# A change to a kernel

A Trainium2 kernel in raw Bass. Each change is traced through the code before it is run; then its result is given, and at the end why.

## The inputs

From the reference program:

~~~python
D_MODEL = 1024
BATCH = 1
SEQ = 512
DEPTH = 2
N_META = 16
EPS = 1e-6
NEG_INF = -1e30
N_A_LAYERS = DEPTH // 2
N_B_LAYERS = DEPTH - N_A_LAYERS
SSM_EXPAND = 2
D_INNER = SSM_EXPAND * D_MODEL
SSM_HEADDIM = 64
SSM_HEADS = D_INNER // SSM_HEADDIM
SSM_GROUPS = 8
SSM_HPG = SSM_HEADS // SSM_GROUPS
SSM_STATE = 128
SSM_CONV = 4
SSM_CHUNK = 256
CONV_DIM = D_INNER + 2 * SSM_GROUPS * SSM_STATE
IN_PROJ_DIM = D_INNER + CONV_DIM + SSM_HEADS
DIFF_HEADS = 8
DIFF_HEAD_DIM = D_MODEL // DIFF_HEADS // 2
DIFF_VDIM = 2 * DIFF_HEAD_DIM
Q_BLOCK = 128
REL_BUCKETS = 32
REL_MAX_DIST = 128
FFN_HIDDEN = (((8 * D_MODEL + 2) // 3) + 255) // 256 * 256
kernel_name = "yoco_mamba2_diffattn_hybrid"
~~~

The reference program's inputs, by name, type and shape:

~~~text
x: float32 [1, 512, 1024]
meta_tokens: float32 [16, 1024]
norm_w: float32 [2, 2, 1024]
ssm_in_w: float32 [1, 1024, 6176]
ssm_conv_w: float32 [1, 4, 4096]
ssm_conv_b: float32 [1, 4096]
ssm_dt_bias: float32 [1, 32]
ssm_a_log: float32 [1, 32]
ssm_d: float32 [1, 32]
ssm_norm_w: float32 [1, 2048]
ssm_out_w: float32 [1, 2048, 1024]
kv_norm_w: float32 [1024]
w_kv: float32 [1024, 2048]
w_q: float32 [1, 1024, 1024]
lam_q1: float32 [1, 64]
lam_k1: float32 [1, 64]
lam_q2: float32 [1, 64]
lam_k2: float32 [1, 64]
subln_w: float32 [1, 128]
w_o: float32 [1, 1024, 1024]
rel_bias: float32 [32, 8]
ffn_w_gu: float32 [2, 1024, 5632]
ffn_w_down: float32 [2, 2816, 1024]
final_norm_w: float32 [1024]
~~~

## The kernel

This version passes the check below. Parts that the changes do not touch are left out, as marked.

~~~python
import math
from contextlib import ExitStack
import numpy as np
import concourse.bass as bass
from concourse import mybir
F32 = mybir.dt.float32
F32R = mybir.dt.float32r
ALU = mybir.AluOpType
ACT = mybir.ActivationFunctionType
P = 128
D = 1024
KT = D // P
META, SEQ = 16, 512
T = META + SEQ
H2 = T // 2
G, HPG = 8, 4
HEADS = G * HPG
TAPS = 4
FT = 22
AH = 8
EARLY = 6
EPS = 1e-6
LAMBDA_INIT = 0.8 - 0.6 * math.exp(-0.3 * 1)
# ... lines 24 to 26 left out
NR, RW = 6, T // 6
DIST = [T - 1 - m for m in range(T - 1 + P)]
ND = len(DIST)
U_IN, N_IN = 1, 1
U_OUT1, N_OUT1 = U_IN + 6 * G, N_IN + 6 * G
# ... lines 32 to 40 left out
C_NORM = 0
C_SSMN = C_NORM + 48
C_DSKIP = C_SSMN + 16
C_CONV = C_DSKIP + 16
C_SUBLN = C_CONV + 4 * G * 5
C_DTB = C_SUBLN + 1
C_ALOG = C_DTB + 1
C_LAM = C_ALOG + 1
C_REL = C_LAM + 4
C_EPS = C_REL + AH
C_ZERO = C_EPS + 2
NPAR = C_ZERO + 1
K_ONES, K_ID, K_MASK, K_HOT = 0, P, 2 * P, 3 * P
K_POS = K_HOT + ND
NCON = K_POS + ND
# ... lines 56 to 58 left out
def ge(eng, sem, value):
    import inspect
    ln=inspect.currentframe().f_back.f_lineno
    if isinstance(value,int): v0=value; kind='s'
    else: v0=FV[id(value)][1]; kind='r'
    LOG.setdefault(ln,set()).add((kind,v0))
    if isinstance(value, int) and value <= 0:
        return
    eng.wait_ge(sem, value)
def at(i, n=1):
    return slice(i, i + n) if isinstance(i, int) else bass.ds(i, n)
def build(nc, w_all, x_t, par_d, con_d, out_d):
    ctx = ExitStack()
    with ctx:
        base = (nc.sbuf_base + 63) // 64 * 64
        top = nc.sbuf_usable_end
        def place(name, shape, dt, off):
            size = 4 * int(np.prod(shape[1:]))
            assert base + off + size <= top, (name, base + off + size - top)
            return nc.alloc_sbuf_tensor_at(name, shape, dt, offset=base + off), off + (size + 31) // 32 * 32
        def sem(name):
            return ctx.enter_context(nc.semaphore(name))
        o = 0
        uh, o = place("uh", [P, KT, T], F32R, o)
        ul, o = place("ul", [P, KT, T], F32R, o)
# ... lines 84 to 93 left out
        rb, o = place("rb", [P, T], F32, o)
        diag, o = place("diag", [RW, NR, RW], F32, o)
        sd, o = place("sd", [RW, 8], F32, o)
        rc, o = place("rc", [RW, 8], F32, o)
        par, o = place("par", [P, NPAR], F32, o)
        con, o = place("con", [P, 3 * P], F32, o)
        lam, o = place("lam", [P, 8], F32, o)
# ... lines 101 to 105 left out
        ident = con[:, K_ID:K_ID + P]
        mask = con[:, K_MASK:K_MASK + P]
        cv, _ = place("cv", [P, 2, 4, T], F32, oh)
        part, _ = place("part", [P, KT, T], F32, 0)
        o = phase
        yh, o = place("yh", [P, 2 * G, T], F32R, o)
        yl0 = o
        yl, o = place("yl", [P, 2 * G, T], F32R, o)
# ... lines 114 to 119 stand in the diff
        zs, o = place("zs", [P, 2, 2, T], F32, o)
        ybuf, o = place("ybuf", [P, 2, T], F32, o)
        y2, o = place("y2", [P, 2, T], F32, o)
        bc, o = place("bc", [P, 2, 2, HPG, P], F32, o)
        Lm, o = place("Lm", [P, 2, HPG, P], F32, o)
        Cs, o = place("Cs", [P, 2, HPG, P], F32, o)
# ... lines 126 to 147 left out
        bias, o = place("bias", [P, 2, T], F32, o)
# ... lines 149 to 154 left out
        acc = [ctx.enter_context(nc.psum_tensor(f"acc{p}", [P, 2, 512], F32)) for p in range(2)]
        psAY = ctx.enter_context(nc.psum_tensor("psAY", [P, 2, 512], F32))
        psA, psY = psAY[:, 0, :], psAY[:, 1, :]
        psS = ctx.enter_context(nc.psum_tensor("psS", [P, 512], F32))
        psF = ctx.enter_context(nc.psum_tensor("psF", [P, 512], F32))
        scr = nc.dram_tensor("scr_acs", [2, HEADS, T], F32, kind="Internal").ap()
        scr_b = nc.dram_tensor("scr_bias", [AH, P * ND], F32, kind="Internal").ap()
        raw_in = [sem(f"raw_in{s}") for s in range(3)]
        hi_ready = sem("hi_ready")
# ... lines 164 to 183 stand in the diff
        xst_done, cs_done, scan_done, stmp_done, st_done, yadd_done = (
            sem("xst_done"), sem("cs_done"), sem("scan_done"), sem("stmp_done"), sem("st_done"), sem("yadd_done"))
        y2_done, f_sq, f_stat, f_sd, f_rc, f_diag, f_bc, f_rb, f_yn, f_hi, f_lo = (
            sem("y2_done"), sem("f_sq"), sem("f_stat"), sem("f_sd"), sem("f_rc"), sem("f_diag"), sem("f_bc"),
            sem("f_rb"), sem("f_yn"), sem("f_hi"), sem("f_lo"))
        part_in = sem("part_in")
        k_hi, k_lo = sem("k_hi"), sem("k_lo")
        bias_in = [sem("bias_in0"), sem("bias_in1")]
        v_t, v_tok, s_mm, s_max, p_exp, p_rec, p_lam, p_half, p_comb = (
            sem("v_t"), sem("v_tok"), sem("s_mm"), sem("s_max"), sem("p_exp"), sem("p_rec"), sem("p_lam"),
            sem("p_half"), sem("p_comb"))
        p_t, p_tc, o_mm, o_out, o2_mm = sem("p_t"), sem("p_tc"), sem("o_mm"), sem("o_out"), sem("o2_mm")
        h_sq, h_stat, h_sd, h_rc, h_diag, h_bc, h_rb, h_on, h_hi, h_lo = (
            sem("h_sq"), sem("h_stat"), sem("h_sd"), sem("h_rc"), sem("h_diag"), sem("h_bc"), sem("h_rb"),
            sem("h_on"), sem("h_hi"), sem("h_lo"))
        silu_done, hid_done, hid_hi, hid_lo = sem("silu_done"), sem("hid_done"), sem("hid_hi"), sem("hid_lo")
        out_f, stored = sem("out_f"), sem("stored")
        block = ctx.enter_context(nc.Block())
        class Idx:
            def __init__(self, first, rate=0, turn=0):
                self.first, self.rate, self.turn = first, rate, turn
            def __add__(self, k):
                return Idx(self.first + k, self.rate, self.turn)
            def mul(self, k, plus=0):
                if not self.rate: return self.first*k+plus
                r = self.turn * (self.rate * k) + (self.first * k + plus)
                FV[id(r)]=(r,self.first*k+plus)
                return r
            @property
            def v(self):
                return self.mul(1)
            def times(self, k, plus=0):
                return Idx(self.first * k + plus, self.rate * k, self.turn)
            def div(self, m):
                assert self.rate % m == 0
                return Idx(self.first // m, self.rate // m, self.turn)
        def load_unit(e, u):
            s = u.first % 3
            ge(e, lo_ready, (u + -2).v)
            e.dma_start(raw[s][:].rearrange("p k c -> p (k c)"),
                        w_all[at(u.v)].rearrange("a p f -> p (a f)")).then_inc(raw_in[s], 16)
        def split_hi(e, u):
            s = u.first % 3
            ge(e, raw_in[s], u.div(3).mul(16, 16))
            ge(e, unit_done, (u + -2).v)
            e.activation(wh[s][:], raw[s][:], ACT.Copy).then_inc(hi_ready, 1)
# ... lines 230 to 233 left out
        def look_ahead(e, split, u):
            if u.rate or u.first + 3 < UNITS:
                split(e, u + 3)
        def multiply(e, u, n, xh, xl, k0=0, ks=KT, first=True, last=True, slices=None, moving=None):
            s, a = u.first % 3, acc[n.first % 2]
            for k in (range(ks) if slices is None else slices):
                if k == 0:
                    ge(e, lo_ready, (u + 1).v)
                    if first:
                        ge(e, acc_free[n.first % 2], n.div(2).v)
                if moving:
                    ge(e, moving[0], moving[1] + k + 1)
                for i, (wt, mv) in enumerate(((wh, xh), (wh, xl), (wl, xh))):
                    for half in range(2):
                        mm = e.matmul(a[:, half, 0:H2], wt[s][:, k, :], mv[:, k0 + k, H2 * half:H2 * half + H2],
                                      start=(first and k == 0 and i == 0), stop=(last and k == ks - 1 and i == 2))
                if k == ks - 1:
                    mm.then_inc(unit_done, 1)
        def halves(t):
            return t.rearrange("p (a b) -> p a b", a=2)
        def taken(e, n):
            ge(e, acc_free[n.first % 2], n.div(2).mul(1, 1))
        def acc_of(n):
            return acc[n.first % 2][:, :, 0:H2]
        def free(ins, n):
            ins.then_inc(acc_free[n.first % 2], 1)
# ... lines 260 to 265 left out
        def on_diagonal(e, sd_sem, rc_sem, dg_sem, count):
            ge(e, sd_sem, count)
            e.reciprocal(rc[0:RW, 0:NR], sd[0:RW, 0:NR]).then_inc(rc_sem, 1)
            ge(e, rc_sem, count)
            e.tensor_tensor(diag[:], ident[0:RW, 0:RW].unsqueeze(1).broadcast_to((RW, NR, RW)),
                            rc[0:RW, 0:NR].unsqueeze(2).broadcast_to((RW, NR, RW)), ALU.mult).then_inc(dg_sem, 1)
        def spread(e, half, psum):
            return e.matmul(psum[:, 0:H2], ones[0:RW, :], diag[:, 3 * half:3 * half + 3, :], start=True, stop=True)
        def norm_stats_pe(e, i):
            ge(e, ssq_done, KT * (i + 1))
            stats(e, ssq[:].unsqueeze(1), 1).then_inc(n_stat, 1)
        def norm_spread_pe(e, i):
            ge(e, n_diag, i + 1)
            spread(e, 0, psA)
            spread(e, 1, psY).then_inc(n_bc, 1)
        def norm_act(e, i):
            ge(e, n_stat, i + 1)
# ... lines 283 to 290 stand in the diff
                ge(e, n_stat, i + 1)
                e.memset(ssq[:], 0.0).then_inc(ssq_zero, 1)
        def square(e, idx, slot, tile):
            ge(e, ssq_done, (idx + -1).v)
            e.activation(sqt[:, slot, :], tile, ACT.Square).then_inc(sq_done, 1)
        def add_squares(e, idx, slot):
            ge(e, sq_done, (idx + 1).v)
            ge(e, ssq_done, idx.v)
            e.tensor_tensor(ssq[:], ssq[:], sqt[:, slot, :], ALU.add).then_inc(ssq_done, 1)
        def residual_act(e, n, m, slot, i, w):
            taken(e, n)
            square(e, m + KT * i, slot, h[:, at(m.v), :].rearrange("p a t -> p (a t)"))
            if w is not None:
                e.activation(uh[:, at(m.v), :].rearrange("p a t -> p (a t)"),
                             h[:, at(m.v), :].rearrange("p a t -> p (a t)"), ACT.Identity,
                             scale=par[:, at((m + C_NORM + 8 * w).v)]).then_inc(u_hi, 1)
        def residual_dve(e, n, done, m, slot, i, w, base):
# ... lines 308 to 312 left out
            if w is not None:
                ge(e, u_hi, (m + KT * i + 1).v)
                e.scalar_tensor_tensor(out=ul[:, at(m.v), :].rearrange("p a t -> p (a t)"), in0=row,
                                       scalar=par[:, at((m + C_NORM + 8 * w).v)],
                                       in1=uh[:, at(m.v), :].rearrange("p a t -> p (a t)").bitcast(F32),
                                       op0=ALU.mult, op1=ALU.subtract).then_inc(u_lo, 1)
# ... lines 319 to 321 left out
                    tile(e, Idx(3 * q, 6, i), Idx(q, 2, i), q)
            for q in range(2):
                tile(e, Idx(18 + 3 * q), Idx(6 + q), q)
        def pair_turns(e, pair):
            with e.Fori(0, 7) as i:
                for q in range(3):
# ... lines 328 to 341 stand in the diff
                    load_unit(sp, Idx(3 + s, 3, i))
            for u in range(3 + 3 * turns, UNITS):
                load_unit(sp, Idx(u))
            for q in range(4):
                ge(sp, out_f, 2 * q + 2)
                sp.dma_start(out_d[:, 2 * q:2 * q + 2, :], h[:, 2 * q:2 * q + 2, META:T]).then_inc(stored, 16)
            sp.wait_ge(stored, 64)
        def u_in(k, j):
            return k.times(6, U_IN + j)
        def n_in(k, j):
            return k.times(6, N_IN + j)
# ... lines 353 to 362 left out
        def out1(k, j):
            m = 6 * (k.first - 8) + j
            return m if m < KT else None
        S_X, S_E, S_S, S_Q, S_P, S_DT, S_ACS, S_DEC, S_DA, S_EXP = range(10)
# ... lines 367 to 375 left out
        def pe_chunk_out(e, g, gp, c):
# ... lines 377 to 384 left out
            for r in range(HPG):
                dst = psY[64 * (r % 2):64 * (r % 2) + 64, P * (r // 2):P * (r // 2) + q]
                mm = e.matmul(dst, xdt[0:q, b, 64 * r:64 * r + 64], Lm[0:q, b, r, 0:q], start=True, stop=(c == 0))
                if c:
                    mm = e.matmul(dst, state[:, 64 * r:64 * r + 64], Cs[:, b, r, 0:q], start=False, stop=True)
            if c < NC - 1:
                mm = e.matmul(psS[:, 0:HPG * 64], Btok[0:q, b, :], xst[0:q, b, :], start=True, stop=True)
            mm.then_inc(scan_done, 1)
# ... lines 393 to 401 stand in the diff
                    multiply(e, Idx(U_OUT1 + m), Idx(N_OUT1 + m), yh, yl)
                if fin and j == 2:
                    ge(e, f_sq, f.mul(1, 1))
                    stats(e, sqt, 2).then_inc(f_stat, 1)
                if fin and j in (3, 4):
                    ge(e, f_diag, f.mul(1, 1))
                    if j == 4:
                        ge(e, f_rb, f.mul(2, 1))
                    spread(e, j - 3, psF).then_inc(f_bc, 1)
# ... lines 411 to 413 left out
                    pe_chunk_out(e, g, gp, j - 1)
            if k.rate == 0 and k.first == 0:
                ge(e, dt_a, 7)
                ge(e, dt_v, 21)
                for c, (t0, q) in enumerate(CH):
                    for i, src in enumerate((S_ACS, S_DT, S_DEC)):
# ... lines 420 to 425 stand in the diff
                if units == "in":
                    u, n = u_in(k, j), n_in(k, j)
                    if 1 <= j <= 4:
# ... lines 429 to 451 stand in the diff
                    e.activation(Lm[0:q, b, :, 0:q], Lm[0:q, b, :, 0:q], ACT.Exp).then_inc(exp_done, 1)
# ... lines 453 to 462 stand in the diff
                if fin and j == 5:
                    ge(e, f_yn, f.mul(2, 2))
                    e.activation(yh[:, at(f.mul(2), 2), :], y2[:], ACT.Copy).then_inc(f_hi, 1)
                if ssd and j < NC - 1:
# ... lines 467 to 473 stand in the diff
                load_decay(e, Idx(0), 0, 0)
        def load_decay(e, g, gp, c):
            t0, q = CH[c]
            b = (gp + c) % 2
            s = g.times(NC, c)
            ge(e, yadd_done, (s + -1).v)
            for i in range(2):
                src = scr[i, at(g.mul(HPG), HPG), t0:t0 + q]
                e.dma_start(bc[:, b, i, :, 0:q], src.unsqueeze(0).broadcast_to((P, HPG, q))).then_inc(bc_in[b], 16)
        def decay_in(e, g, c, b):
            ge(e, bc_in[b], g.times(NC, c).div(2).mul(32, 32))
        def dve_step(e, k, kp, units, ssd, fin):
            g, gp, f = k + -1, 1 - kp, k + -2
            for j in range(6):
                if fin and j == 0:
                    ge(e, yadd_done, f.mul(NC, NC))
                    ge(e, f_lo, f.mul(1, 1))
                    e.tensor_tensor(y2[:], ybuf[:], zs[:, kp], ALU.mult).then_inc(y2_done, 1)
                if ssd and j < NC:
# ... lines 493 to 497 left out
                    e.tensor_tensor(xdt[0:q, b, :].rearrange("p (r c) -> p r c", r=HPG),
                                    psA[0:q, 0:2 * P].rearrange("p (r c) -> p r c", r=HPG),
                                    tok[0:q, j, 1, heads].unsqueeze(2).broadcast_to((q, HPG, 64)),
                                    ALU.mult).then_inc(xdt_done, 1)
                    e.tensor_copy(Btok[0:q, b, :], psA[0:q, 2 * P:3 * P])
                    e.tensor_tensor(cbm[0:q, b, 0:q], psA[0:q, 3 * P:3 * P + q], mask[0:q, 0:q],
                                    ALU.mult).then_inc(cbm_done, 1)
                    decay_in(e, g, j, b)
                    for r in range(HPG):
# ... lines 507 to 533 stand in the diff
                    ge(e, unit_done, U_OUT1 + m + 1)
                    free(e.tensor_tensor(halves(part[:, m, :]), acc_of(Idx(N_OUT1 + m)), halves(part[:, m, :]),
                                         ALU.add), Idx(N_OUT1 + m))
                if ssd and j >= 1:
                    c = j - 1
                    t0, q = CH[c]
                    b = (gp + c) % 2
                    ge(e, scan_done, g.mul(NC, c + 1))
                    if c == 0:
                        e.tensor_copy(state[:], psS[:, 0:HPG * 64]).then_inc(st_done, 1)
                    elif c < NC - 1:
                        ge(e, st_done, g.mul(NC - 1, c))
                        e.tensor_tensor(stmp[:].rearrange("p (r c) -> p r c", r=HPG),
                                        state[:].rearrange("p (r c) -> p r c", r=HPG),
                                        bc[:, b, 1, :, q - 1:q].broadcast_to((P, HPG, 64)),
                                        ALU.mult).then_inc(stmp_done, 1)
                        ge(e, stmp_done, g.mul(NC - 2, c))
                        e.tensor_tensor(state[:], psS[:, 0:HPG * 64], stmp[:], ALU.add).then_inc(st_done, 1)
                    if c == 0:
                        ge(e, y2_done, g.v)
                    for i in range(2):
                        ins = e.scalar_tensor_tensor(out=ybuf[:, i, t0:t0 + q], in0=cv[:, gp, 2 + i, t0:t0 + q],
# ... lines 556 to 561 stand in the diff
                    ge(e, cbm_done, g.mul(NC, j + 1))
# ... lines 563 to 570 stand in the diff
                        e.scalar_tensor_tensor(out=y2[:, i, :], in0=y2[:, i, :],
                                               scalar=par[:, at(f.mul(2, C_SSMN + i))], in1=rb[:],
                                               op0=ALU.mult, op1=ALU.mult).then_inc(f_yn, 1)
                    ge(e, f_hi, f.mul(1, 1))
# ... lines 575 to 580 stand in the diff
                e.tensor_copy(tok[0:META, 0, :, :], psF[0:META, 0:3 * HEADS].rearrange("p (i h) -> p i h", i=3))
                e.tensor_copy(tok[:, 1:NC, :, :],
                              psF[:, 3 * HEADS:3 * NC * HEADS].rearrange("p (c i h) -> p c i h", i=3, h=HEADS)
                              ).then_inc(tok_ready, 1)
                ge(e, tok_ready, 1)
# ... lines 586 to 594 stand in the diff
            e.tensor_scalar(t(S_S), t(S_E), 2.0, None, ALU.add).then_inc(dt_v, 1)
            ge(e, dt_v, 2)
            e.reciprocal(t(S_Q), t(S_S)).then_inc(dt_v, 1)
            ge(e, dt_v, 3)
            e.tensor_tensor(t(S_S), t(S_E), t(S_Q), ALU.mult).then_inc(dt_v, 1)
            ge(e, dt_v, 4)
# ... lines 601 to 606 stand in the diff
            for c in ATANH[1:]:
                ge(e, dt_v, done)
                e.scalar_tensor_tensor(out=t(S_P), in0=t(S_P), scalar=c, in1=t(S_Q), op0=ALU.add,
                                       op1=ALU.mult).then_inc(dt_v, 1)
                done += 1
            ge(e, dt_v, done)
            e.scalar_tensor_tensor(out=t(S_P), in0=t(S_P), scalar=1.0, in1=t(S_S), op0=ALU.add,
                                   op1=ALU.mult).then_inc(dt_v, 1)
            e.tensor_scalar(t(S_X), t(S_X), 0.0, None, ALU.max).then_inc(dt_v, 1)
            ge(e, dt_v, done + 2)
            e.scalar_tensor_tensor(out=t(S_DT), in0=t(S_P), scalar=2.0, in1=t(S_X), op0=ALU.mult,
                                   op1=ALU.add).then_inc(dt_v, 1)
            ge(e, dt_v, done + 3)
            ge(e, dt_a, 1)
            e.tensor_scalar(t(S_DA), t(S_DT), negA[:, 0:1], -1.0, ALU.mult, ALU.mult).then_inc(dt_v, 1)
            ge(e, dt_v, done + 4)
            for t0, q in CH:
                e.tensor_tensor_scan(dt_tmp[:, S_ACS, t0:t0 + q], dt_tmp[:, S_DA, t0:t0 + q],
                                     par[0:HEADS, C_ZERO:C_ZERO + 1].broadcast_to((HEADS, q)), 0.0,
                                     ALU.add, ALU.add).then_inc(dt_v, 1)
            assert done + 4 + NC == 21
        def dt_exp_act(e):
            ge(e, dt_v, 1)
            e.activation(dt_tmp[:, S_E, :], dt_tmp[:, S_E, :], ACT.Exp).then_inc(dt_a, 1)
        def dt_tables_act(e):
            ge(e, dt_v, 21)
            for t0, q in CH:
                e.activation(dt_tmp[:, S_DEC, t0:t0 + q], dt_tmp[:, S_ACS, t0:t0 + q], ACT.Exp, scale=-1.0,
                             bias=dt_tmp[:, S_ACS, t0 + q - 1:t0 + q]).then_inc(dt_a, 1)
            e.activation(dt_tmp[:, S_EXP, :], dt_tmp[:, S_ACS, :], ACT.Exp).then_inc(dt_a, 1)
            e.dma_start(scr[0], dt_tmp[:, S_ACS, :]).then_inc(scr_out, 16)
            ge(e, dt_a, 8)
            e.dma_start(scr[1], dt_tmp[:, S_EXP, :]).then_inc(scr_out, 16)
        def pool_step(e, k, kp, units, ssd, fin):
            g, gp = k + -1, 1 - kp
            if ssd:
                if k.rate == 0 and k.first == 1:
                    ge(e, tok_ready, 1)
                e.tensor_copy(decg[:, gp], tok[:, :, 2, at(g.mul(HPG), HPG)]).then_inc(decg_done, 1)
# ... lines 646 to 679 left out
        def act_pair(e, u, n, i, slot, ff):
# ... lines 681 to 686 left out
            e.activation(hh[:, at(i.v), :].rearrange("p a t -> p (a t)"), vb[:, slot, :],
                         ACT.Copy).then_inc(hid_hi, 1)
# ... lines 689 to 721 left out
        def pool_ffn(e, u0, u1):
            for t in range(2):
                look_ahead(e, split_lo, Idx(u0 + t))
            def pair(e, du, t, slot):
                look_ahead(e, split_lo, du + u0)
                look_ahead(e, split_lo, du + (u0 + 1))
            def tile(e, du, m, slot):
                for t in range(3):
                    look_ahead(e, split_lo, du + (u1 + t))
            pair_turns(e, pair)
# ... lines 732 to 739 stand in the diff
        FB_AFTER = 3
        def att_steps(e, step, first):
            first(e)
            step(e, Idx(1), 1, True, True, False)
            with e.Fori(0, 3) as i:
                step(e, Idx(2, 2, i), 0, True, True, True)
                step(e, Idx(3, 2, i), 1, True, True, True)
# ... lines 747 to 759 left out
        def pe_att(e, k, kp, units, att, fin):
            g, gp, f = k + -1, 1 - kp, k + -2
            for ev in ORDER:
                what = ev[0]
                if what == "x" and units:
                    j = ev[1]
                    multiply(e, u_att(k, j), n_att(k, j), kh if j else uh, kl if j else ul,
                             slices=range(ev[2], ev[3]))
                elif what == "x":
                    for s in early_slices(k, ev):
# ... lines 770 to 772 left out
                        multiply(e, Idx(U_O1 + m), Idx(N_O1 + m), oTh, oTl, ks=EARLY,
                                 slices=range(s % EARLY, s % EARLY + 1))
                elif what == "vt" and att:
# ... lines 776 to 781 left out
                    e.transpose(psF[0:META, P:2 * P], vT[:, 0:META], ident).then_inc(v_t, 1)
# ... lines 783 to 864 left out
        def act_att(e, k, kp, units, att, fin):
            g, gp, f, fp = k + -1, 1 - kp, k + -2, kp
            for ev in ORDER:
# ... lines 868 to 878 left out
                elif what == "s" and att:
# ... lines 880 to 882 left out
                    e.activation(pr[:, s, c, 0:n], pr[:, s, c, 0:n], ACT.Exp, scale=-1.0,
                                 bias=sm[:, s, c:c + 1], accum_out=sm[:, s, 2 + c:3 + c]).then_inc(p_exp, 1)
# ... lines 885 to 892 left out
                elif what == "fs" and fin:
                    ge(e, h_stat, f.mul(1, 1))
                    e.activation(sd[0:RW, 0:NR], psF[0:RW, 2 * P:2 * P + NR], ACT.Sqrt, scale=1.0 / P,
                                 bias=par[0:RW, C_EPS:C_EPS + 1]).then_inc(h_sd, 1)
# ... lines 897 to 902 left out
        def act_att_first(e):
            ge(e, unit_done, U_KVQ)
            for k in range(KT):
                e.activation(kh[:, k, :], h[:, k, :], ACT.Identity,
                             scale=par[:, C_NORM + 16 + k:C_NORM + 17 + k]).then_inc(k_hi, 1)
# ... lines 908 to 912 left out
        def dve_att(e, k, kp, units, att, fin):
            g, gp, f, fp = k + -1, 1 - kp, k + -2, kp
            for ev in ORDER:
# ... lines 916 to 943 left out
                elif what == "c" and att:
# ... lines 945 to 954 left out
                    e.scalar_tensor_tensor(out=pr[:, s, 0, 0:n], in0=pr[:, s, 1, 0:n], scalar=sm[:, s, 6:7],
                                           in1=pr[:, s, 0, 0:n], op0=ALU.mult, op1=ALU.add).then_inc(p_comb, 1)
                elif what == "o" and att:
                    t0, q = CH[BLOCKS[ev[1]]]
                    ge(e, o_mm, g.mul(NC, ev[1] + 1))
                    e.tensor_copy(oraw[:, gp, t0:t0 + q], psF[:, 0:q]).then_inc(o_out, 1)
                elif what == "fd" and fin:
                    on_diagonal(e, h_sd, h_rc, h_diag, f.mul(1, 1))
                elif what == "fw" and fin:
                    ge(e, h_rb, f.mul(1, 1))
                    e.scalar_tensor_tensor(out=on[:], in0=oraw[:, fp, :], scalar=lam[:, 6:7], in1=rb2[:],
                                           op0=ALU.mult, op1=ALU.mult).then_inc(h_on, 1)
                elif what == "fl" and fin:
                    ge(e, h_hi, f.mul(1, 1))
                    e.tensor_tensor(oTl[:, at(f.v), :].rearrange("p a t -> p (a t)"), on[:],
                                    oTh[:, at(f.v), :].rearrange("p a t -> p (a t)").bitcast(F32),
                                    ALU.subtract).then_inc(h_lo, 1)
        def take_qkv(e, k, kp, j):
# ... lines 973 to 977 left out
            else:
                dst = kT[:, kp, :] if j == 1 else vT[:]
                free(e.tensor_tensor(halves(dst), acc_of(n), halves(rb[:]), ALU.mult), n)
        def dve_att_first(e):
            for k in range(KT):
                ge(e, k_hi, k + 1)
                e.scalar_tensor_tensor(out=kl[:, k, :], in0=h[:, k, :], scalar=par[:, C_NORM + 16 + k:C_NORM + 17 + k],
                                       in1=kh[:, k, :].bitcast(F32), op0=ALU.mult, op1=ALU.subtract).then_inc(k_lo, 1)
# ... lines 986 to 990 left out
        def pool_att(e, k, kp, units, att, fin):
            for ev in ORDER:
                if ev[0] == "end" and units:
                    look_ahead(e, split_lo, u_att(k, ev[1]))
                elif ev[0] == "x" and not units:
                    for m in early_done(k, ev):
                        look_ahead(e, split_lo, Idx(U_O1 + m))
        def pool_att_first(e):
            for j in range(3):
# ... lines 1000 to 1017 stand in the diff
                multiply(pe, Idx(U_OUT2 + m), Idx(N_OUT2 + m), yh[:, KT:, :], yl[:, KT:, :])
            pe_ffn(pe, U_GU0, N_GU0, U_DN0, N_DN0, 0, 1)
            att_steps(pe, pe_att, pe_att_first)
            pe_o2(pe)
            pe_ffn(pe, U_GU1, N_GU1, U_DN1, N_DN1, 1, 3)
            norm_stats_pe(pe, 4)
            norm_spread_pe(pe, 4)
        @block.scalar
# ... lines 1026 to 1045 stand in the diff
                act_step(e, k, kp, units, ssd, fin)
            def reload(e):
                ge(e, unit_done, U_OUT1)
                e.dma_start(part[:], x_t).then_inc(part_in, 16)
            ssd_steps(act, step, reload)
            for m in range(KT):
                look_ahead(act, split_hi, Idx(U_OUT2 + m))
# ... lines 1053 to 1062 left out
        def _(dve):
            ge(dve, par_in, 16)
            dve.tensor_tensor(lam[0:64, 0:2], par[0:64, C_LAM:C_LAM + 2], par[0:64, C_LAM + 2:C_LAM + 4],
                              ALU.mult).then_inc(setup, 1)
            dve.tensor_scalar(par[:, C_CONV:C_SUBLN], par[:, C_CONV:C_SUBLN], 0.5, None, ALU.mult).then_inc(setup, 1)
            dve.tensor_scalar(lam[:, 6:7], par[:, C_SUBLN:C_SUBLN + 1], 1.0 - LAMBDA_INIT, None,
                              ALU.mult).then_inc(setup, 1)
# ... lines 1070 to 1098 stand in the diff
            for m in range(KT):
                residual_dve(dve, Idx(N_OUT2 + m), (unit_done, U_OUT2 + m + 1), Idx(m), m % 2, 1, 1, part)
            dve_ffn(dve, U_GU0, N_GU0, U_DN0, N_DN0, 0, 1, 3)
            att_steps(dve, dve_att, dve_att_first)
            for m in range(KT):
                residual_dve(dve, Idx(N_O2 + m), o2_done(m), Idx(m), m % 2, 3, 4, h)
# ... lines 1105 to 1107 left out
            for k in range(KT):
                dve.scalar_tensor_tensor(out=h[:, k, :], in0=h[:, k, :],
                                         scalar=par[:, C_NORM + 40 + k:C_NORM + 41 + k], in1=rb[:],
                                         op0=ALU.mult, op1=ALU.mult).then_inc(out_f, 1)
# ... lines 1112 to 1131 left out
def constants():
    con = np.zeros((P, NCON), np.float32)
# ... lines 1134 to 1139 left out
def lay_out(a):
# ... lines 1141 to 1145 left out
    col = lambda m, t: m[:, P * t:P * t + P]
# ... lines 1147 to 1171 left out
    par = np.zeros((P, NPAR), np.float32)
# ... lines 1173 to 1206 left out
~~~

## The check

Each version is built for the chip and then run in the instruction-level simulator with its race detector on. The run must end, and the outputs must be finite and agree with the reference within bounds. A version can fail by a data race, a semaphore race, a deadlock, NaN or inf, wrong values, a read of memory that it has not written, or a refusal by the build. The simulator fills memory that was never written with NaN and refuses most reads of bytes that still belong to an earlier tile.

## Change 1, to the kernel above

~~~diff
--- before.py
+++ after.py
@@ -114,6 +114,7 @@
         dt_tmp, _ = place("dt_tmp", [HEADS, 10, T], F32, yl0 + 4 * T * 6)
         cong, _ = place("cong", [BUCKETS, 2 * ND], F32, phase + 4 * T * 6)
         gvec, _ = place("gvec", [AH, ND], F32, phase + 4 * T * 12)
+        rb0, o = place("rb0", [P, T], F32, o)
         rawc, o = place("rawc", [P, T + TAPS - 1], F32, o)
         th, o = place("th", [P, T], F32, o)
         zth, o = place("zth", [P, T], F32, o)
@@ -164,20 +165,21 @@
         lo_ready = sem("lo_ready")
         unit_done = sem("unit_done")
         acc_free = [sem("acc_free0"), sem("acc_free1")]
-        x_in, par_in, con_in, cong_in = sem("x_in"), sem("par_in"), sem("con_in"), sem("cong_in")
+        par_in, con_in, cong_in = sem("par_in"), sem("con_in"), sem("cong_in")
         x_sem = [sem(f"x_in{q}") for q in range(4)]
         sq_done, ssq_done, ssq_zero = sem("sq_done"), sem("ssq_done"), sem("ssq_zero")
         n_stat, n_sd, n_rc, n_diag = sem("n_stat"), sem("n_sd"), sem("n_rc"), sem("n_diag")
         n_bc, n_rb = sem("n_bc"), sem("n_rb")
         decg_done = sem("decg_done")
-        u_f, u_hi, u_lo = sem("u_f"), sem("u_hi"), sem("u_lo")
+        u_hi, u_lo = sem("u_hi"), sem("u_lo")
         setup = sem("setup")
         lam_mm, lam_exp, hot_mm, gvec_out = sem("lam_mm"), sem("lam_exp"), sem("hot_mm"), sem("gvec_out")
-        dt_v, dt_a, tok_t, tok_ready, scr_out = (
-            sem("dt_v"), sem("dt_a"), sem("tok_t"), sem("tok_ready"), sem("scr_out"))
-        raw_copied, tap2_done, tap1_done, taps_done = (
-            sem("raw_copied"), sem("tap2_done"), sem("tap1_done"), sem("taps_done"))
-        tanh_done, conv_ready, ztanh_done = sem("tanh_done"), sem("conv_ready"), sem("ztanh_done")
+        dt_x, dt_v, dt_a, tok_t, tok_ready, scr_out = (
+            sem("dt_x"), sem("dt_v"), sem("dt_a"), sem("tok_t"), sem("tok_ready"), sem("scr_out"))
+        tap3_done, tap2_done, tap1_done, taps_done = (
+            sem("tap3_done"), sem("tap2_done"), sem("tap1_done"), sem("taps_done"))
+        tanh_done, conv_ready, ztanh_done, z_done = (
+            sem("tanh_done"), sem("conv_ready"), sem("ztanh_done"), sem("z_done"))
         bc_in = [sem("bc_in0"), sem("bc_in1")]
         chunk_t, xdt_done, cbm_done, seg_done, exp_done, wt_done = (
             sem("chunk_t"), sem("xdt_done"), sem("cbm_done"), sem("seg_done"), sem("exp_done"), sem("wt_done"))
@@ -283,8 +285,9 @@
             e.activation(sd[0:RW, 0:NR], psF[0:RW, 0:NR], ACT.Sqrt, scale=1.0 / D,
                          bias=par[0:RW, C_EPS:C_EPS + 1]).then_inc(n_sd, 1)
             ge(e, n_bc, i + 1)
-            e.activation(rb[:, 0:H2], psA[:, 0:H2], ACT.Copy)
-            e.activation(rb[:, H2:T], psY[:, 0:H2], ACT.Copy).then_inc(n_rb, 1)
+            dst = rb if i else rb0
+            e.activation(dst[:, 0:H2], psA[:, 0:H2], ACT.Copy)
+            e.activation(dst[:, H2:T], psY[:, 0:H2], ACT.Copy).then_inc(n_rb, 1)
         def norm_dve(e, i):
             on_diagonal(e, n_sd, n_rc, n_diag, i + 1)
             if i < 4:
@@ -328,14 +331,14 @@
                     pair(e, Idx(2 + 2 * q, 6, i), Idx(1 + q, 3, i), (1 + q) % 3)
         @block.sync
         def _(sp):
+            sp.dma_start(par[:], par_d).then_inc(par_in, 16)
+            load_unit(sp, Idx(0))
             for q in range(4):
                 sp.dma_start(h[:, 2 * q:2 * q + 2, :], x_t[:, 2 * q:2 * q + 2, :]).then_inc(x_sem[q], 16)
-                if q == 0:
-                    sp.dma_start(par[:], par_d).then_inc(par_in, 16)
-                    sp.dma_start(con[:], con_d[:, 0:3 * P]).then_inc(con_in, 16)
+            sp.dma_start(con[:], con_d[:, 0:3 * P]).then_inc(con_in, 16)
+            load_unit(sp, Idx(1))
+            load_unit(sp, Idx(2))
             sp.dma_start(cong[:], con_d[0:BUCKETS, K_HOT:NCON]).then_inc(cong_in, 16)
-            for u in range(3):
-                load_unit(sp, Idx(u))
             turns = (UNITS - 3) // 3
             with sp.Fori(0, turns) as i:
                 for s in range(3):
@@ -393,9 +396,9 @@
         def pe_step(e, k, kp, units, ssd, fin):
             g, gp, f = k + -1, 1 - kp, k + -2
             for j in range(6):
-                if units == "in":
+                if units == "in" and (k.rate or k.first or j):
                     multiply(e, u_in(k, j), n_in(k, j), uh, ul)
-                elif out1(k, j) is not None:
+                elif units == "out" and out1(k, j) is not None:
                     m = out1(k, j)
                     if m == 0:
                         ge(e, f_lo, 1 + 4)
@@ -420,6 +423,10 @@
                         mm = e.transpose(psF[0:q, (3 * c + i) * HEADS:(3 * c + i + 1) * HEADS],
                                          dt_tmp[:, src, t0:t0 + q], ident[0:HEADS, 0:HEADS])
                 mm.then_inc(tok_t, 1)
+        def gate_sd(e, f):
+            ge(e, f_stat, f.mul(1, 1))
+            e.activation(sd[0:RW, 0:NR], psF[0:RW, 0:NR], ACT.Sqrt, scale=1.0 / (2 * P),
+                         bias=par[0:RW, C_EPS + 1:C_EPS + 2]).then_inc(f_sd, 1)
         def act_step(e, k, kp, units, ssd, fin):
             g, gp, f = k + -1, 1 - kp, k + -2
             for j in range(6):
@@ -429,23 +436,26 @@
                         ge(e, taps_done, k.mul(4, j))
                         ge(e, conv_ready, k.mul(4, j - 1))
                         e.activation(th[:], cv[:, kp, j - 1, :], ACT.Tanh).then_inc(tanh_done, 1)
-                    ge(e, unit_done, (u + 1).v)
                     if j < 4:
-                        ge(e, taps_done, k.mul(4, j))
-                        col = k.mul(20, C_CONV + 5 * j)
-                        e.activation(halves(rawc[:, TAPS - 1:]), acc_of(n), ACT.Copy).then_inc(raw_copied, 1)
+                        taken(e, n)
                         ge(e, yadd_done, (k + -1).mul(NC))
                         ge(e, cs_done, (k + -1).mul(NC - 1))
-                        free(e.activation(halves(cv[:, kp, j, :]), acc_of(n), ACT.Identity,
-                                          scale=par[:, at(col + 3)], bias=par[:, at(col + 4)]), n)
+                        col = k.mul(20, C_CONV + 5 * j)
+                        e.activation(cv[:, kp, j, :], rawc[:, TAPS - 1:], ACT.Identity,
+                                     scale=par[:, at(col + 3)], bias=par[:, at(col + 4)]).then_inc(tap3_done, 1)
                     else:
-                        prev = n + (-1 if j == 5 else -5)
-                        if k.rate or prev.first >= N_IN + 4:
-                            taken(e, prev)
-                        e.activation(halves(zth[:]), acc_of(n), ACT.Tanh, scale=0.5).then_inc(ztanh_done, 1)
+                        taken(e, n)
+                        ge(e, z_done, k.mul(2, j - 4))
+                        e.activation(zth[:], zs[:, kp, j - 4, :], ACT.Tanh, scale=0.5).then_inc(ztanh_done, 1)
+                    if fin and j == 2:
+                        gate_sd(e, f)
+                    ge(e, unit_done, (u + 1).v)
                     look_ahead(e, split_hi, u)
-                elif out1(k, j) is not None:
-                    look_ahead(e, split_hi, Idx(U_OUT1 + out1(k, j)))
+                else:
+                    if fin and j == 2:
+                        gate_sd(e, f)
+                    if out1(k, j) is not None:
+                        look_ahead(e, split_hi, Idx(U_OUT1 + out1(k, j)))
                 if ssd and j < NC:
                     q, b = CH[j][1], (gp + j) % 2
                     ge(e, seg_done, g.mul(NC, j + 1))
@@ -453,10 +463,6 @@
                 if fin and j == 1:
                     ge(e, y2_done, f.mul(1, 1))
                     e.activation(sqt[:], y2[:], ACT.Square).then_inc(f_sq, 1)
-                if fin and j == 2:
-                    ge(e, f_stat, f.mul(1, 1))
-                    e.activation(sd[0:RW, 0:NR], psF[0:RW, 0:NR], ACT.Sqrt, scale=1.0 / (2 * P),
-                                 bias=par[0:RW, C_EPS + 1:C_EPS + 2]).then_inc(f_sd, 1)
                 if fin and j in (3, 4):
                     ge(e, f_bc, f.mul(2, j - 2))
                     e.activation(rb[:, H2 * (j - 3):H2 * (j - 2)], psF[:, 0:H2], ACT.Copy).then_inc(f_rb, 1)
@@ -467,7 +473,13 @@
                     load_decay(e, g, gp, j + 1)
                 if ssd and j == NC - 1 and units == "in":
                     load_decay(e, g + 1, kp, 0)
+                if k.rate == 0 and k.first == 0 and j == 1:
+                    ge(e, lam_mm, 1)
+                    e.activation(lam[:, 2:4], psS[:, 0:2], ACT.Exp).then_inc(lam_exp, 1)
                 if k.rate == 0 and k.first == 0 and j == 2:
+                    ge(e, setup, 7)
+                    e.dma_start(scr_b.rearrange("h (p m) -> h p m", m=ND),
+                                gvec[:].unsqueeze(1).broadcast_to((AH, P, ND))).then_inc(gvec_out, 16)
                     dt_tables_act(e)
             if k.rate == 0 and k.first == 0:
                 ge(e, scr_out, 32)
@@ -507,27 +519,30 @@
                         ins = e.tensor_scalar(Lm[0:q, b, r, 0:q], bc[0:q, b, 0, r, 0:q],
                                               tok[0:q, j, 0, at(g.mul(HPG, r))], 0.0, ALU.subtract, ALU.min)
                     ins.then_inc(seg_done, 1)
+                if fin and j == 2:
+                    on_diagonal(e, f_sd, f_rc, f_diag, f.mul(1, 1))
+                if units == "in":
+                    n = n_in(k, j)
+                    ge(e, unit_done, (u_in(k, j) + 1).v)
+                    if j < 4:
+                        ge(e, taps_done, k.mul(4, j))
+                        free(e.tensor_tensor(halves(rawc[:, TAPS - 1:]), acc_of(n), halves(rb0[:]), ALU.mult), n)
+                    else:
+                        ge(e, y2_done, (k + -1).v)
+                        free(e.tensor_tensor(halves(zs[:, kp, j - 4, :]), acc_of(n), halves(rb0[:]), ALU.mult), n)
                 if units == "in" and 1 <= j <= 4:
                     ge(e, tanh_done, k.mul(4, j))
                     e.scalar_tensor_tensor(out=cv[:, kp, j - 1, :], in0=th[:], scalar=1.0, in1=cv[:, kp, j - 1, :],
                                            op0=ALU.add, op1=ALU.mult).then_inc(conv_ready, 1)
                 if units == "in":
-                    n = n_in(k, j)
                     if j < 4:
-                        taken(e, n)
-                        for tap, before, after in ((2, None, tap2_done), (1, tap2_done, tap1_done),
+                        for tap, before, after in ((2, tap3_done, tap2_done), (1, tap2_done, tap1_done),
                                                    (0, tap1_done, taps_done)):
-                            if before:
-                                ge(e, before, k.mul(4, j + 1))
+                            ge(e, before, k.mul(4, j + 1))
                             e.scalar_tensor_tensor(out=cv[:, kp, j, :], in0=rawc[:, tap:tap + T],
                                                    scalar=par[:, at(k.mul(20, C_CONV + 5 * j + tap))],
                                                    in1=cv[:, kp, j, :], op0=ALU.mult, op1=ALU.add
                                                    ).then_inc(after, 1)
-                    else:
-                        ge(e, ztanh_done, k.mul(2, j - 3))
-                        ge(e, y2_done, (k + -1).v)
-                        free(e.scalar_tensor_tensor(out=halves(zs[:, kp, j - 4, :]), in0=halves(zth[:]), scalar=1.0,
-                                                    in1=acc_of(n), op0=ALU.add, op1=ALU.mult), n)
                 elif out1(k, j) is not None:
                     m = out1(k, j)
                     ge(e, part_in, 16)
@@ -556,6 +571,10 @@
                                                      scalar=par[:, at(g.mul(2, C_DSKIP + i))],
                                                      in1=psY[:, P * i:P * i + q], op0=ALU.mult, op1=ALU.add)
                     ins.then_inc(yadd_done, 1)
+                if units == "in" and j >= 4:
+                    ge(e, ztanh_done, k.mul(2, j - 3))
+                    e.scalar_tensor_tensor(out=zs[:, kp, j - 4, :], in0=zth[:], scalar=1.0, in1=zs[:, kp, j - 4, :],
+                                           op0=ALU.add, op1=ALU.mult).then_inc(z_done, 1)
                 if ssd and j < NC:
                     q, b = CH[j][1], (gp + j) % 2
                     ge(e, exp_done, g.mul(NC, j + 1))
@@ -563,8 +582,6 @@
                     e.tensor_tensor(Lm[0:q, b, :, 0:q], Lm[0:q, b, :, 0:q],
                                     cbm[0:q, b, 0:q].unsqueeze(1).broadcast_to((q, HPG, q)),
                                     ALU.mult).then_inc(wt_done, 1)
-                if fin and j == 2:
-                    on_diagonal(e, f_sd, f_rc, f_diag, f.mul(1, 1))
                 if fin and j == 5:
                     ge(e, f_rb, f.mul(2, 2))
                     for i in range(2):
@@ -575,6 +592,7 @@
                     e.tensor_tensor(yl[:, at(f.mul(2), 2), :], y2[:],
                                     yh[:, at(f.mul(2), 2), :].bitcast(F32), ALU.subtract).then_inc(f_lo, 1)
                 if k.rate == 0 and k.first == 0 and j == 1:
+                    attention_constants(e)
                     dt_second(e)
             if k.rate == 0 and k.first == 0:
                 ge(e, tok_t, 1)
@@ -586,9 +604,10 @@
         def dt_first(e):
             t = lambda i: dt_tmp[:, i, :]
             ge(e, unit_done, 1)
-            free(e.tensor_scalar(halves(t(S_X)), acc[0][0:HEADS, :, 0:H2], par[0:HEADS, C_DTB:C_DTB + 1], None,
-                                 ALU.add), Idx(0))
+            free(e.tensor_tensor(halves(t(S_Q)), acc[0][0:HEADS, :, 0:H2], halves(rb0[0:HEADS, :]), ALU.mult), Idx(0))
             taken(e, Idx(0))
+            e.tensor_scalar(t(S_X), t(S_Q), par[0:HEADS, C_DTB:C_DTB + 1], None, ALU.add).then_inc(dt_x, 1)
+            ge(e, dt_x, 1)
             e.scalar_tensor_tensor(out=t(S_E), in0=t(S_X), scalar=-1.0, in1=t(S_X), op0=ALU.mult,
                                    op1=ALU.min).then_inc(dt_v, 1)
             ge(e, dt_a, 2)
@@ -601,6 +620,16 @@
             e.tensor_tensor(t(S_Q), t(S_S), t(S_S), ALU.mult).then_inc(dt_v, 1)
             ge(e, dt_v, 5)
             e.tensor_scalar(t(S_P), t(S_Q), ATANH[0], None, ALU.mult).then_inc(dt_v, 1)
+        def attention_constants(e):
+            ge(e, lam_exp, 1)
+            e.tensor_tensor(lam[:, 4:5], lam[:, 3:4], lam[:, 2:3], ALU.subtract).then_inc(setup, 1)
+            ge(e, setup, 4)
+            e.tensor_scalar(lam[:, 5:6], lam[:, 4:5], -LAMBDA_INIT, None, ALU.add).then_inc(setup, 1)
+            ge(e, hot_mm, 1)
+            e.scalar_tensor_tensor(out=gvec[:, 0:512], in0=psA[0:AH, 0:512], scalar=-1.0,
+                                     in1=cong[0:AH, ND:ND + 512], op0=ALU.mult, op1=ALU.add).then_inc(setup, 1)
+            e.scalar_tensor_tensor(out=gvec[:, 512:ND], in0=psY[0:AH, 0:ND - 512], scalar=-1.0,
+                                     in1=cong[0:AH, ND + 512:2 * ND], op0=ALU.mult, op1=ALU.add).then_inc(setup, 1)
         def dt_second(e):
             t = lambda i: dt_tmp[:, i, :]
             done = 6
@@ -732,8 +761,8 @@
             down_turns(e, tile)
         BLOCKS = [4, 3, 2, 1, 0]
         ORDER = [("s", 0, 0), ("x", 0, 0, 2), ("fq",), ("s", 0, 1), ("vt",), ("x", 0, 2, 4), ("c", 0), ("s", 1, 0),
-                 ("s", 1, 1), ("x", 0, 4, 6), ("t", 0), ("x", 0, 6, 8), ("end", 0), ("o", 0), ("fs",), ("c", 1),
-                 ("s", 2, 0), ("s", 2, 1), ("x", 1, 0, 2), ("fd",), ("t", 1), ("x", 1, 2, 4), ("fb",), ("o", 1),
+                 ("s", 1, 1), ("x", 0, 4, 6), ("t", 0), ("x", 0, 6, 8), ("end", 0), ("o", 0), ("c", 1),
+                 ("s", 2, 0), ("s", 2, 1), ("fs",), ("x", 1, 0, 2), ("fd",), ("t", 1), ("x", 1, 2, 4), ("fb",), ("o", 1),
                  ("c", 2), ("s", 3, 0), ("s", 3, 1), ("x", 1, 4, 6), ("t", 2), ("fw",), ("x", 1, 6, 8), ("end", 1),
                  ("o", 2), ("c", 3), ("s", 4, 0), ("s", 4, 1), ("x", 2, 0, 2), ("t", 3), ("fl",), ("x", 2, 2, 4),
                  ("o", 3), ("c", 4), ("x", 2, 4, 6), ("t", 4), ("x", 2, 6, 8), ("end", 2), ("o", 4)]
@@ -1000,18 +1029,19 @@
                 look_ahead(e, split_lo, Idx(U_KVQ + j))
         @block.tensor
         def _(pe):
+            multiply(pe, Idx(0), Idx(0), uh, ul, moving=(u_lo, 0))
             ge(pe, con_in, 16)
+            norm_stats_pe(pe, 0)
+            multiply(pe, Idx(1), Idx(1), uh, ul, slices=range(0, 4))
+            norm_spread_pe(pe, 0)
+            multiply(pe, Idx(1), Idx(1), uh, ul, slices=range(4, KT))
             ge(pe, setup, 1)
             pe.matmul(psS[:, 0:2], ones[0:64, :], lam[0:64, 0:2], start=True, stop=True).then_inc(lam_mm, 1)
             ge(pe, cong_in, 16)
-            ge(pe, par_in, 16)
+            ge(pe, n_rb, 1)
             pe.matmul(psA[0:AH, 0:512], par[0:BUCKETS, C_REL:C_REL + AH], cong[:, 0:512], start=True, stop=True)
             pe.matmul(psY[0:AH, 0:ND - 512], par[0:BUCKETS, C_REL:C_REL + AH], cong[:, 512:ND],
                       start=True, stop=True).then_inc(hot_mm, 1)
-            norm_stats_pe(pe, 0)
-            ge(pe, setup, 7)
-            norm_spread_pe(pe, 0)
-            multiply(pe, Idx(0), Idx(0), uh, ul, moving=(u_lo, 0))
             ssd_steps(pe, pe_step)
             ge(pe, f_lo, 1 + G)
             for m in range(KT):
@@ -1026,20 +1056,15 @@
         def _(act):
             ge(act, par_in, 16)
             act.activation(negA[:, 0:1], par[0:HEADS, C_ALOG:C_ALOG + 1], ACT.Exp).then_inc(dt_a, 1)
-            ge(act, lam_mm, 1)
-            act.activation(lam[:, 2:4], psS[:, 0:2], ACT.Exp).then_inc(lam_exp, 1)
+            split_hi(act, Idx(0))
             for k in range(KT):
                 ge(act, x_sem[k // 2], 16)
+                act.activation(uh[:, k, :], h[:, k, :], ACT.Identity,
+                               scale=par[:, C_NORM + k:C_NORM + k + 1]).then_inc(u_hi, 1)
                 square(act, Idx(k), k % 2, h[:, k, :])
-            ge(act, setup, 7)
-            act.dma_start(scr_b.rearrange("h (p m) -> h p m", m=ND),
-                          gvec[:].unsqueeze(1).broadcast_to((AH, P, ND))).then_inc(gvec_out, 16)
+                if k in (3, 6):
+                    split_hi(act, Idx(k // 3))
             norm_act(act, 0)
-            for u in range(3):
-                split_hi(act, Idx(u))
-            for k in range(KT):
-                ge(act, u_f, k + 1)
-                act.activation(uh[:, k, :], h[:, k, :], ACT.Copy).then_inc(u_hi, 1)
             dt_exp_act(act)
             look_ahead(act, split_hi, Idx(0))
             def step(e, k, kp, units, ssd, fin):
@@ -1070,29 +1095,15 @@
             dve.memset(ssq[:], 0.0).then_inc(ssq_zero, 1)
             dve.memset(rawc[:, 0:TAPS - 1], 0.0)
             dve.memset(tok[:], 0.0).then_inc(f_lo, 1)
-            ge(dve, lam_exp, 1)
-            dve.tensor_tensor(lam[:, 4:5], lam[:, 3:4], lam[:, 2:3], ALU.subtract).then_inc(setup, 1)
-            ge(dve, setup, 4)
-            dve.tensor_scalar(lam[:, 5:6], lam[:, 4:5], -LAMBDA_INIT, None, ALU.add).then_inc(setup, 1)
-            ge(dve, hot_mm, 1)
-            dve.scalar_tensor_tensor(out=gvec[:, 0:512], in0=psA[0:AH, 0:512], scalar=-1.0,
-                                     in1=cong[0:AH, ND:ND + 512], op0=ALU.mult, op1=ALU.add).then_inc(setup, 1)
-            dve.scalar_tensor_tensor(out=gvec[:, 512:ND], in0=psY[0:AH, 0:ND - 512], scalar=-1.0,
-                                     in1=cong[0:AH, ND + 512:2 * ND], op0=ALU.mult, op1=ALU.add).then_inc(setup, 1)
             ge(dve, ssq_zero, 1)
             for k in range(KT):
+                ge(dve, u_hi, k + 1)
+                dve.scalar_tensor_tensor(out=ul[:, k, :], in0=h[:, k, :], scalar=par[:, C_NORM + k:C_NORM + k + 1],
+                                         in1=uh[:, k, :].bitcast(F32), op0=ALU.mult,
+                                         op1=ALU.subtract).then_inc(u_lo, 1)
                 add_squares(dve, Idx(k), k % 2)
             norm_dve(dve, 0)
             ge(dve, n_rb, 1)
-            def lo_of(k):
-                ge(dve, u_hi, k + 1)
-                dve.tensor_tensor(ul[:, k, :], h[:, k, :], uh[:, k, :].bitcast(F32), ALU.subtract).then_inc(u_lo, 1)
-            for k in range(KT):
-                dve.scalar_tensor_tensor(out=h[:, k, :], in0=h[:, k, :], scalar=par[:, C_NORM + k:C_NORM + k + 1],
-                                         in1=rb[:], op0=ALU.mult, op1=ALU.mult).then_inc(u_f, 1)
-                if k:
-                    lo_of(k - 1)
-            lo_of(KT - 1)
             dt_first(dve)
             ssd_steps(dve, dve_step)
             ge(dve, ssq_zero, 2)
~~~

### Trace

1. Hunks in order.
- `rb0` [P, T] F32 is placed after `yl`.
- Semaphores: `x_in`, `u_f`, `raw_copied` go; `dt_x`, `tap3_done`, `z_done` come.
- `norm_act`: copies psA/psY into `rb0` for i = 0, `rb` otherwise.
- sync: DMA order changes; unit 0 comes before x.
- `pe_step`: skips k=0, j=0; the "out" test is explicit.
- `act_step`: `gate_sd` becomes a helper; taps, z and the gate's place are rewritten; lam exp (psS) and the gvec DMA move into k=0.
- `dve_step`: `on_diagonal` moves up; DVE evacuates acc into `rawc`/`zs` times `rb0`; z is finished later.
- `dt_first` scales by `rb0`; `attention_constants` becomes a function.
- `ORDER`: ("fs",) moves two entries later.
- Preambles of PE, ACT and DVE are reordered; `uh`/`ul` are formed from unnormalised h.

2. `rb0`: does anything use its bytes? `dt_tmp` begins at yl0 + 4·T·6 and spans 10 rows of T, so it ends at yl0 + 4·T·16, exactly the end of `yl`. `rb0` starts there. Growth is 2112 bytes per partition; the total cannot be formed from the printed lines. Its writer is `norm_act(e, 0)` with `n_rb`; DVE runs `ge(dve, n_rb, 1)` before `dt_first`. That read is covered.

3. Preamble liveness. SP loads units 0, 1 and 2; `load_unit` waits for lo_ready at -2, -1 and 0, all skipped. ACT's `split_hi(act, Idx(0))` waits raw_in[0] at 16, and units 1 and 2 follow at k = 3 and 6. PE's first multiply waits `u_lo` at 1 to 8; DVE gives those after `u_hi` at k+1. `square` for k waits ssq_done at k-1, and DVE adds in step. `norm_stats_pe` needs ssq_done 8; `norm_spread_pe` needs n_diag 1, from DVE after n_sd, from ACT after n_stat. Unit 1 slices 0..4 need lo_ready 2; Pool's lines are left out. No cycle shows.

4. PE lost `ge(pe, par_in, 16)` before reading `par` for hot_mm. Is the read ordered? PE waits `setup` at 1, incremented by DVE after its own par_in wait, so it is. hot_mm overwrites psA/psY only after n_rb 1, which follows ACT's copies.

5. lam and gvec at k=0. DVE at j=1 waits lam_exp; ACT gives it at j=1 after `taken(e, n)` for n = 2, which DVE frees earlier in j=1. `setup` reaches 3 + 4 = 7, which ACT awaits at j=2. PE waits dt_a 7 and dt_v 21 before leaving k=0, so psA, psY and psS are read before group 0's chunk work. Closed.

6. `dt_first`: S_Q is written, acc_free[0] reaches 1, S_X is written with dt_x 1, and S_E then counts dt_v 1. The later numbers keep their values.

7. Taps. DVE writes `rawc` after taps_done 4k+j; ACT reads it after `taken`, raising tap3_done; tap 2 waits tap3_done 4k+j+1. At k=0, j=0 these are 0 (skipped), then 1. At k=3, j=2: 14, then 15. At k=7, j=3: 31, then 32. Order holds, ACT's read of `rawc` included.

8. z. DVE writes zs after y2_done k-1; ACT waits acc_free and z_done 2k+j-4, then raises ztanh_done; DVE waits 2k+j-3. At k=2, j=4: 4, then 5; at j=5: 5, then 6. At k=7, j=5: 15, then 16. DVE's wait comes after its free in the same j, so ACT can get through.

9. The gate at j=2, in a step with both `units == "in"` and `fin`. `f = k + -2`, G = 8, and `out1` starts at k = 8, so the groups' arithmetic gives such steps for k = 2 to 7. The step driver's own lines are left out, but f = 0 must finish somewhere and k = 2 still has input units. Take k = 2, j = 2.
- DVE first meets `if fin and j == 2: on_diagonal(e, f_sd, f_rc, f_diag, f.mul(1, 1))`. Its first line is `ge(e, sd_sem, count)`, so it waits for f_sd ≥ 1.
- Only after it stands `free(e.tensor_tensor(halves(rawc[:, TAPS - 1:]), acc_of(n), halves(rb0[:]), ALU.mult), n)`.
- ACT at j = 2 does the tanh, then `if j < 4: taken(e, n)`, and only further down `if fin and j == 2: gate_sd(e, f)`, which raises f_sd.

10. Could that `taken` already be met? n = N_IN + 6·2 + 2 = 15, so it is acc[1] with count 15 // 2 + 1 = 8. Earlier frees of acc_free[1] come from n = 1, 3, 5, 7, 9, 11, 13: seven. The eighth is DVE's free of n = 15, the one behind `on_diagonal`. Could f_sd come from elsewhere? `gate_sd` is its only printed increment: in the in-units branch it follows `taken`, and the old place after the exp is removed. f_sd is 0 and 1 is wanted. ACT waits on DVE and DVE on ACT. Each queue is in order (the Trainium skill's PSUM page calls the ScalarE and VectorE queues strict FIFO), so neither can go past its wait.

11. Is another release possible? The other operands of the cycle are ready: PE's unit 15 can complete, since it needs acc_free[1] at 7, and f_stat can arrive after f_sq from ACT's j = 1. That changes nothing, because ACT does not reach `gate_sd`. The cycle does not depend on timing.

12. Remaining place: in `ORDER`, ("fs",) follows the "s" 2 entries and still precedes ("fd",), so h_sd precedes its DVE wait. Before the change the gate had ACT work that did not wait on DVE's free at j = 2 (ACT itself read acc), which is what the new evacuation reverses.

13. Weighing: the preamble, taps, z and constants close on their waits; space cannot be formed and gives no ground. The cycle at k = 2, j = 2 between acc_free[1] ≥ 8 and f_sd ≥ 1 holds on every schedule and comes before any output. The forecast is a hang.

Verdict before the run: it deadlocks (chance of passing: 4 in 100).

### Result

The version deadlocked.

~~~text
DeadlockException: Deadlock detected!
simulate(): machine quiescent with 12 timeline(s) still parked — deadlock:
  Core 0: DVE waits for ACT, ACT waits for DVE.
  The program has branches, so an instruction said to be still to come may never run.
  Core 0: DVE is stuck at I-8618 (Reciprocal, kernel.py:270): f_sd (Sem163) is 0 and must be >= 1. ACT I-6700 (Activation, kernel.py:428) would add 1, but comes 4 instructions after I-6685, where ACT is stuck; 3 more instructions would add to it.
  Core 0: ACT is stuck at I-6685 (EventSemaphore, just before kernel.py:444): acc_free1 (Sem107) is 7 and must be >= 8. DVE I-8444 (TensorTensor, kernel.py:529) adds 1 on each pass of its loop, and DVE is stuck in that loop at I-8618; 39 more instructions would add to it.
  Core 0: PE is stuck at I-1248 (Matmult, kernel.py:275): f_diag (Sem165) is 0 and must be >= 1. DVE I-8620 (TensorTensor, kernel.py:272) would add 1, but comes 1 instruction after I-8618, where DVE is stuck; 3 more instructions would add to it.
  Core 0: PL is stuck at I-10659 (TensorTensor, kernel.py:235): hi_ready (Sem103) is 18 and must be >= 19. ACT I-6608 (Activation, k
~~~

## Trying a fix

Steps 9 and 10 found it: DVE stuck on f_sd (0, needs 1), ACT on acc_free1 (7, needs 8); PE's f_diag wait follows. The message is cut in PL's entry. Repair: free before `on_diagonal`; moving that block alone leaves ACT's rewritten order intact.

~~~diff
--- before.py
+++ after.py
@@ -520,6 +520,4 @@
                                               tok[0:q, j, 0, at(g.mul(HPG, r))], 0.0, ALU.subtract, ALU.min)
                     ins.then_inc(seg_done, 1)
-                if fin and j == 2:
-                    on_diagonal(e, f_sd, f_rc, f_diag, f.mul(1, 1))
                 if units == "in":
                     n = n_in(k, j)
@@ -531,4 +529,6 @@
                         ge(e, y2_done, (k + -1).v)
                         free(e.tensor_tensor(halves(zs[:, kp, j - 4, :]), acc_of(n), halves(rb0[:]), ALU.mult), n)
+                if fin and j == 2:
+                    on_diagonal(e, f_sd, f_rc, f_diag, f.mul(1, 1))
                 if units == "in" and 1 <= j <= 4:
                     ge(e, tanh_done, k.mul(4, j))
~~~

DVE's free of n = 15 raises acc_free1 to 8, so ACT passes `taken`, writes tap 3 and reaches `gate_sd`; f_sd then releases `on_diagonal` and PE's f_diag wait. No count or byte of space changes. In the output steps the block still precedes DVE's free where j = 2 has one, but ACT does not wait for that free. The remaining risk is a later race or wrong value that the deadlock hid, above all in left-out lines; a pass is likely. Chance of passing: 83 in 100.

The patched version passed the check.

The run confirms the forecast: the deadlock is gone and no second fault showed in the check; the patched version was not run on a chip. The patch cures the fault and adds no wait. It gives up one part of the change: `on_diagonal` no longer precedes DVE's evacuation in the input steps. `gate_sd` above `taken(e, n)` would be another place to mend, which no run tested.

## Why change 1 failed

Rule, from the code and the message: two in-order queues must not each wait for an increment that stands behind the other's wait.

In the kernel before the change, ACT itself freed the accumulator at j = 2, and `on_diagonal` stood after DVE's `wt_done` work, so neither wait closed a cycle.

A chip would hang as well, since the same semaphores and FIFO queues decide it; not run.

The trace in hindsight. The forecast of the trace was right, and by the real cause: steps 9 and 10 decided it, and the message shows the counts that step 10 derived. One detail is false: step 1 says of `ORDER` that ("fs",) "moves two entries later"; it moves three, past ("c", 1), ("s", 2, 0) and ("s", 2, 1). This has no bearing on the fault.

Step 9 inferred from the groups' arithmetic, with the step driver unprinted, that k = 2 has both input units and a finish; the two parked waits bear out such a step. Step 3 left Pool's lines open, and step 2 the space total; the passing run of the patched version closes both for the simulator.

To carry over. When an increment moves to another engine's queue, or a wait or an increment moves within its own queue, list the waits that stand before each increment. Then follow each wait to the increment it needs and on to the waits before that increment, and check that the path never comes back to the first wait. Do this also for the steps where optional branches coincide.
